# A change to a kernel

A Trainium2 kernel in Tile for eight cores. Each change is traced through the code before it is run; then its result is given, and at the end why.

## The inputs

From the reference program:

~~~python
D_MODEL = 1024
BATCH = 1
SEQ = 512
DEPTH = 2
CHUNK = 64
EPS = 1e-6
ROPE_THETA = 10000.0
A_WIDTH = 512
A_GROUPS = 4
A_GROUP_DIM = A_WIDTH // A_GROUPS
A_BLOCK = 128
B_HEADS = 4
B_HEAD_DIM = 128
B_WIDTH = B_HEADS * B_HEAD_DIM
IDX_HEADS = 8
IDX_DIM = 64
TOPK_MAX = 256
Q_BLOCK = 128
SPLIT_SIZES = (A_WIDTH, A_WIDTH, A_WIDTH,
               B_WIDTH, B_WIDTH, B_WIDTH, B_WIDTH,
               IDX_HEADS * IDX_DIM, IDX_DIM, IDX_HEADS,
               D_MODEL, D_MODEL)
IN_WIDTH = sum(SPLIT_SIZES)
kernel_name = "hybrid_gmlp_dsa_gated_trunk"
_drawn_inputs = setup_float32
def setup_float32(seed: int = 0) -> dict:
    key = jax.random.key(0)
    ks = jax.random.split(key, 16)
    f32 = jnp.float32
    nrm = lambda k, shape, scale: jax.random.normal(k, shape, f32) * scale
    return {
        "x": jax.random.normal(ks[0], (BATCH, SEQ, D_MODEL), f32),
        "norm_g": 1.0 + nrm(ks[1], (DEPTH, D_MODEL), 0.02),
        "w_in": nrm(ks[2], (DEPTH, D_MODEL, IN_WIDTH), D_MODEL ** -0.5),
        "gate_b": nrm(ks[3], (DEPTH, 2, D_MODEL), 0.02),
        "a_ln_g": 1.0 + nrm(ks[4], (DEPTH, A_WIDTH), 0.02),
        "a_ln_b": nrm(ks[5], (DEPTH, A_WIDTH), 0.02),
        "a_ws": nrm(ks[6], (DEPTH, A_GROUPS, A_BLOCK, A_BLOCK), A_BLOCK ** -0.5),
        "a_bs": 1.0 + nrm(ks[7], (DEPTH, A_GROUPS, A_BLOCK), 0.02),
        "q_norm_g": 1.0 + nrm(ks[8], (DEPTH, B_HEAD_DIM), 0.02),
        "k_norm_g": 1.0 + nrm(ks[9], (DEPTH, B_HEAD_DIM), 0.02),
        "w_oa": nrm(ks[10], (DEPTH, A_WIDTH, D_MODEL), A_WIDTH ** -0.5),
        "w_ob": nrm(ks[11], (DEPTH, B_WIDTH, D_MODEL), B_WIDTH ** -0.5),
        "w_out": nrm(ks[12], (DEPTH, D_MODEL, D_MODEL), D_MODEL ** -0.5),
    }
def setup_float32(seed=0):
    import zlib
    import numpy as np
    out = dict(_drawn_inputs(seed))
    spreads = {}
    factors = {'norm_g': 3.473,
     'gate_b': 8.0,
     'a_ln_g': 8.0,
     'a_ln_b': 8.0,
     'a_bs': 8.0,
     'q_norm_g': 8.0,
     'k_norm_g': 8.0}
    for name, (base, spread) in spreads.items():
        noise = np.random.default_rng([zlib.crc32(name.encode()), seed]).standard_normal(out[name].shape)
        drawn = base * np.exp(spread * noise) if base else spread * noise
        out[name] = __import__('jax').numpy.asarray(drawn.astype(out[name].dtype))
    for name, factor in factors.items():
        out[name] = (out[name] * factor).astype(out[name].dtype)
    return out
def setup_inputs():
    return {k: jnp.asarray(v).astype(jnp.bfloat16) for k, v in setup_float32(0).items()}
~~~

## The kernel

This version passes the check below.

~~~python
import numpy as np
import ml_dtypes
import concourse.bass as bass
from concourse import mybir
from concourse.kernels.custom_comms.operand import get_peer_info
from concourse.libnrt import ArmIdentity
AF = mybir.ActivationFunctionType
ALU = mybir.AluOpType
AX = mybir.AxisListType
BF = mybir.dt.bfloat16
F16 = mybir.dt.float16
F32 = mybir.dt.float32
I32 = mybir.dt.int32
EPS = 1e-6
NEG = -1.0e30
NEGT = -1.0e29
GONE = -3.0e38
GROUPS = [list(range(8))]
ROUNDS = 11
OUT = range(0, 8, 2)
C_U, C_V, C_Z, C_BQ, C_BK, C_BV, C_BZ, C_IQ, C_GA, C_GB = (
    0, 512, 1024, 1536, 2048, 2560, 3072, 3584, 4168, 5192)
def input_shard_spec():
    return {"x": (None, ("core_a", "core_b", "hbm"), None)}
def _tables():
    pos = np.arange(512, dtype=np.float32)
    def rope(dim):
        inv = (10000.0 ** (-np.arange(0, dim, 2, dtype=np.float32) / dim)).astype(np.float32)
        ang = pos[:, None] * inv[None, :]
        return np.cos(ang).astype(np.float32), np.sin(ang).astype(np.float32)
    ci, si = rope(64)
    cq, sq = rope(128)
    core = np.zeros((8, 128, 140), np.float32)
    p = np.arange(128)
    f = p % 32
    sgn = np.where((p % 64) < 32, -1.0, 1.0).astype(np.float32)
    for c in range(8):
        rows = slice(64 * c, 64 * c + 64)
        core[c, :, 0:64] = ci[rows, :][:, f].T
        core[c, :, 64:128] = si[rows, :][:, f].T * sgn[:, None]
        core[c, :, 128] = np.where((c % 2 == 0) & (p >= 64), 0.0, 1.0)
        core[c, c // 4, 130] = 1.0
        core[c, :, 131:139] = np.where(np.arange(8) > c, NEG, 0.0)
    rq = np.zeros((128, 2, 4, 64), np.float32)
    for n in range(4):
        rq[:, 0, n, :] = cq[128 * n:128 * n + 128]
        rq[:, 1, n, :] = sq[128 * n:128 * n + 128]
    return core, rq.reshape(128, 512).astype(np.float16)
class InOrder:
    def __init__(self, tc, eng):
        self.tc, self.eng, self.last = tc, eng, None
    def chain(self, ins):
        if self.last is not None:
            after(self.tc, ins, self.last, mybir.DependencyClass.NoSync)
        self.last = ins
    def __getattr__(self, name):
        fn = getattr(self.eng, name)
        def call(*args, **kw):
            i = fn(*args, **kw)
            self.chain(i.ins)
            return i
        return call
def after(tc, later, earlier, kind=mybir.DependencyClass.Sync):
    reason = mybir.DependencyReason.DATA if kind == mybir.DependencyClass.Sync else mybir.DependencyReason.SCHED_ONLY
    tc.add_manual_dep(later, earlier.name, mybir.DependencyInfo(kind, reason))
def kernel(tc, ins, outs):
    nc = tc.nc
    out = outs[0]
    core_np, rq_np = _tables()
    core_t = nc.inline_tensor(core_np, "t_core")
    rq_t = nc.inline_tensor(rq_np, "t_rq")
    pid = nc.sync.partition_id()
    pida = nc.scalar.partition_id()
    V, A, G, T, S = (InOrder(tc, e) for e in (nc.vector, nc.scalar, nc.gpsimd, nc.tensor, nc.sync))
    with tc.sbuf_pool(name="sb", bufs=1) as sb, tc.sbuf_pool(name="wk", bufs=1) as wk, tc.psum_pool(name="ps", bufs=8) as ps:
        def bank(shape, dt=F32, tag="t"):
            return ps.tile(shape, dt, name="bk_" + tag, tag=tag, bufs={"c": 3, "t": 2, "s": 1, "d": 1}[tag])
        def st(shape, dt, name):
            return sb.tile(shape, dt, name=name)
        def bc(ap, shape):
            return ap.to_broadcast(shape)
        G_ = [None]
        def load(t, src):
            i = S.dma_start(out=t, in_=src)
            if G_[0] is not None:
                after(tc, i.ins, G_[0])
        xn = st([64, 1024], BF, "xn")
        load(xn[:], ins["x"][0])
        vec = st([16, 128], BF, "vec")
        sel = st([128, 2, 2, 64], BF, "sel")
        perm = st([128, 2, 2, 32], BF, "perm")
        qkr = st([2, 2, 128], BF, "qkr")
        eyeb = st([128, 128], BF, "eyeb")
        eye16 = st([128, 128], F16, "eye16")
        onesb = st([128, 128], BF, "onesb")
        gbr = st([4, 128], BF, "gbr")
        core = st([128, 140], F32, "core")
        adm = st([128, 8], BF, "adm")
        rq = st([128, 2, 4, 64], F16, "rq")
        W = [{}, {}]
        def weights(l):
            d, w = W[l], ins["w_in"][l]
            rows = "(a p) n -> p a n"
            def tile(key, shape, name=None):
                if key not in d:
                    d[key] = wk.tile(shape, BF, name=name or key)
                return d[key]
            def cols(key, col, n, name=None, o=0, tot=None, ks=slice(0, 8)):
                t = tile(key, [128, 8, tot or n], name)
                load(t[:, ks, o:o + n], w[128 * ks.start:128 * ks.stop, col].rearrange(rows, p=128))
            if l:
                yield lambda: cols("idx", slice(C_IQ + 512, C_IQ + 584), 72, o=512, tot=584)
            n = 512 if l else 584
            for h in range(2):
                yield lambda h=h: cols("idx", slice(C_IQ, C_IQ + n), n, tot=584, ks=slice(4 * h, 4 * h + 4))
                if l == 0 and h == 0:
                    yield lambda: load(vec[0:16, :], ins["norm_g"][:, :].rearrange("l (k p) -> (l k) p", p=128))
            def small0():
                load(core[:], core_t[bass.ds(pid, 1)].rearrange("o p f -> p (o f)"))
                load(qkr[0:1, :, :], ins["q_norm_g"][:, :])
                load(qkr[1:2, :, :], ins["k_norm_g"][:, :])
                for l in range(2):
                    load(gbr[2 * l:2 * l + 2, :], ins["gate_b"][l].rearrange("a n -> (a n)")[bass.ds(pid * 256, 256)].rearrange("(j p) -> j p", p=128))
            if l == 0:
                yield small0
            cv = bass.ds(pid * 128 + (pid + 4) // 8 * (C_BV - C_V + 512) * -1 + C_BV, 128)
            def small():
                load(rq[:], rq_t[:, :].rearrange("p (a n d) -> p a n d", a=2, n=4))
            yield lambda: cols("vq", bass.ds(pid * 128 + C_BQ, 128), 128, o=128, tot=256)
            if l == 0:
                yield small
            def small2():
                t = tile("ws", [64, 4, 128])
                load(t[:], ins["a_ws"][l, :, bass.ds((pid % 2) * 64, 64), :].rearrange("g i j -> i g j"))
                t = tile("row", [1, 1280])
                load(t[:, 768:1280], ins["a_ln_g"][l:l + 1, :])
                load(t[:, 0:512], ins["a_ln_b"][l:l + 1, :])
                load(t[:, 512:768].rearrange("o (g i) -> o g i", g=4), ins["a_bs"][l:l + 1, :, bass.ds((pid % 2) * 64, 64)])
            yield lambda: cols("vq", cv, 128, tot=256)
            yield lambda: cols("uz", bass.ds(pid * 256 + (pid + 6) // 8 * 512 + pid // 4 * 1536, 256), 256)
            yield small2
            yield lambda: cols("g", bass.ds(pid * 256 + C_GA, 256), 256)
            def ow(key, a, b, n):
                t = tile(key, [128, n, 1024], f"{key}{l}")
                load(t[:, a:b, :], ins[key][l, 128 * a:128 * b, :].rearrange(rows, p=128))
            for h in range(2):
                yield lambda h=h: ow("w_oa", 2 * h, 2 * h + 2, 4)
            for h in range(2):
                yield lambda h=h: ow("w_out", h, h + 1, 8)
            for h in range(2):
                yield lambda h=h: ow("w_ob", 2 * h, 2 * h + 2, 4)
            for a, b in ((2, 4), (4, 5), (5, 6), (6, 8)):
                yield lambda a=a, b=b: ow("w_out", a, b, 8)
        todo = [*weights(0), *weights(1)]
        def pump(n, gate):
            G_[0] = gate.ins if isinstance(gate, bass.BassInstruction) else gate
            for _ in range(n):
                if todo:
                    todo.pop(0)()
        pump(6, None)
        V.memset(onesb[:], 1.0)
        G.affine_select(out=eyeb[:], in_=onesb[:], pattern=[[-1, 128]], compare_op=ALU.is_equal, fill=0.0, base=0, channel_multiplier=1)
        G.tensor_copy(out=eye16[:], in_=eyeb[:])
        ones2 = st([128, 256], BF, "ones2")
        V.memset(ones2[:], 1.0)
        G.affine_select(out=sel[:], in_=ones2[:].rearrange("p (a h j) -> p a h j", a=2, h=2), pattern=[[-64, 2], [0, 2], [-1, 64]], compare_op=ALU.is_equal, fill=0.0, base=0, channel_multiplier=1)
        G.affine_select(out=perm[:], in_=ones2[:, 0:128].rearrange("p (a h j) -> p a h j", a=2, h=2), pattern=[[-64, 2], [32, 2], [-1, 32]], compare_op=ALU.is_equal, fill=0.0, base=-32, channel_multiplier=1)
        selb = sel[:].rearrange("p a h j -> p (a h j)")
        permb = perm[:].rearrange("p a h j -> p (a h j)")
        eyeb, eye16, onesb = eyeb[:], eye16[:], onesb[:]
        ones32 = st([64, 128], F32, "ones32")
        V.memset(ones32[:], 1.0)
        ones16 = st([64, 128], BF, "ones16")
        V.memset(ones16[:], 1.0)
        mhalf = st([128, 4], F32, "mhalf")
        V.memset(mhalf[:], -0.5)
        warm = st([128, 512], BF, "warm")
        V.memset(warm[:], 1.0)
        def heat(dst, n, gate=None):
            for i in range(n):
                m = T.matmul(dst, lhsT=warm[:, 0:128], rhs=warm[:, 0:dst.shape[-1]], start=True, stop=True, skip_group_check=True)
                if gate is not None and i == 0:
                    after(tc, m.ins, gate.ins)
        hb = bank([128, 512], tag="s")
        heat(hb[:], 4)
        xT = st([128, 8, 64], F32, "xT")
        x1 = st([128, 8, 64], F32, "x1T")
        pv = bank([128, 16], BF)
        vecT = st([128, 16], F32, "vecT")
        gbh = st([128, 4], F32, "gbh")
        yA = [st([64, 8, 256], BF, f"yA{q}") for q in range(len(OUT))]
        for l in range(2):
            d = W[l]
            def wt(shape, dt, name):
                return wk.tile(shape, dt, name=name)
            kiT = wt([128, 8, 64], F16, "kiT")
            hA = [wt([128, 4, 8, 64], F16, f"hA{q}") for q in range(2)]
            kvA = wt([128, 8, 512], F16, "kvA")
            qvA = wt([128, 8, 128], F16, "qvA")
            g1 = wt([128, 8, 128], F16, "g1")
            g2 = wt([128, 8, 128], F16, "g2")
            shared = [kiT[:], hA[0][:], qvA[:], kvA[:], g1[:], g2[:], hA[1][:]] + ([y[:] for y in yA] if l else [])
            with tc.collective(replica_groups=GROUPS, shared_outs=shared, sems=len(shared)) as cc:
                def send(i, dst, src, pat):
                    n0 = len(nc.cur_bb.bb.instructions)
                    inc = cc.remote_dma_broadcast_einops(dst, src, remote_sem=cc.sems[i], **pat)
                    trig = [t for t in nc.cur_bb.bb.instructions[n0:] if "Trigger" in type(t).__name__][-1]
                    G.chain(trig)
                    cc.wait_inc(cc.sems[i], inc, acquire=[dst])
                    return trig
                GATHER = dict(repeat="R p f -> S p R f")
                hT = wt([128, 8, 64], F16, "hT")
                if l == 0:
                    hi = hT
                    ss = wt([64, 2], F32, "ss")
                    sqj = wt([64, 1024], BF, "sqj")
                    A.activation(out=sqj[:, 0:512], in_=xn[:, 0:512], func=AF.Square, accum_out=ss[:, 0:1])
                    V.scalar_tensor_tensor(out=sqj[:, 512:1024], in0=xn[:, 512:1024], scalar=1.0, in1=xn[:, 512:1024], op0=ALU.mult, op1=ALU.mult, accum_out=ss[:, 1:2])
                    ms = wt([64, 1], F32, "ms")
                    V.tensor_scalar(out=ms[:], in0=ss[:, 1:2], scalar1=1.0 / 1024, scalar2=EPS, op0=ALU.mult, op1=ALU.add)
                    V.scalar_tensor_tensor(out=ms[:], in0=ss[:, 0:1], scalar=1.0 / 1024, in1=ms[:], op0=ALU.mult, op1=ALU.add)
                    rstd = wt([64, 1], F32, "rstd")
                    G.tensor_tensor(out=rstd[:], in0=ms[:], in1=mhalf[0:64, 0:1], op=ALU.pow)
                    heat(hb[:], 6)
                    dg = [wt([64, 64], BF, f"dg{q}") for q in range(2)]
                    V.tensor_scalar(out=dg[0][:], in0=eyeb[0:64, 0:64], scalar1=rstd[:], scalar2=None, op0=ALU.mult)
                    V.scalar_tensor_tensor(out=dg[1][:], in0=eyeb[0:64, 0:64], scalar=rstd[:], in1=dg[0][:], op0=ALU.mult, op1=ALU.subtract)
                    ph = bank([128, 8, 64], tag="c")
                    for k in range(8):
                        for q in range(2):
                            T.matmul(ph[:, k, :], lhsT=xn[:, k * 128:k * 128 + 128], rhs=dg[q][:], start=(q == 0), stop=(q == 1))
                    T.transpose(pv[:, 0:16], vec[0:16, :], eyeb[0:16, 0:16])
                    A.copy(vecT[:, 0:16], pv[:, 0:16])
                    pb = bank([128, 8, 64], BF, tag="c")
                    for k in range(8):
                        T.transpose(pb[:, k, :], xn[:, k * 128:k * 128 + 128], eyeb[0:64, 0:64])
                    pr1 = bank([128, 64])
                    for q in range(2):
                        T.matmul(pr1[:], lhsT=ones16[:], rhs=dg[q][:], start=(q == 0), stop=(q == 1))
                    pgb = bank([128, 4], BF)
                    T.transpose(pgb[:], gbr[:], eyeb[0:4, 0:4])
                    r1b = wt([128, 64], F32, "r1b")
                    A.copy(xT[:], pb[:])
                    A.copy(r1b[:], pr1[:])
                    A.activation(out=gbh[:], in_=pgb[:], func=AF.Copy, scale=0.5)
                    for hf in range(2):
                        o = slice(4 * hf, 4 * hf + 4)
                        V.tensor_tensor(out=hT[:, o, :], in0=ph[:, o, :], in1=bc(vecT[:, o].unsqueeze(2), [128, 4, 64]), op=ALU.mult)
                    send(1, hA[0][:], hT[:, 0:4, :], dict(repeat="R p k i -> S p k R i"))
                    c12 = wt([64, 2], F32, "c12")
                    gr = wt([128, 8, 64], F32, "gr")
                else:
                    hi = wt([128, 8, 64], F16, "hi")
                    sq = wt([128, 8, 64], BF, "sq")
                    xg = wt([128, 8, 64], F32, "xg")
                    hb = bank([128, 512], tag="s")
                    for hf in range(2):
                        o = slice(4 * hf, 4 * hf + 4)
                        A.activation(out=sq[:, o, :], in_=xT[:, o, :], func=AF.Square)
                        V.tensor_tensor(out=hi[:, o, :], in0=xT[:, o, :], in1=gr[:, o, :], op=ALU.mult)
                        G.tensor_tensor(out=xg[:, o, :], in0=xT[:, o, :], in1=gr[:, o, :], op=ALU.mult)
                    heat(hb[:], 2)
                    pss = bank([64, 1])
                    for k in range(8):
                        T.matmul(pss[:], lhsT=sq[:, k, :], rhs=onesb[:, 0:1], start=(k == 0), stop=(k == 7))
                    ms = wt([64, 1], F32, "ms")
                    rstd = wt([64, 1], F32, "rstd")
                    dg = wt([64, 64], F32, "dg")
                    prs = bank([128, 64])
                wi = d["idx"]
                pk = bank([128, 72], tag="c")
                pi = [bank([128, 128], tag="c") for _ in range(2)]
                def proj(h, *bb):
                    for b in bb:
                        for k in range(4 * h, 4 * h + 4):
                            if b == 0:
                                for s in range(2):
                                    T.matmul(pk[64 * s:64 * s + 64, 0:64], lhsT=wi[:, k, 512:576], rhs=hi[:, k, :], start=(k == 0), stop=(k == 7), skip_group_check=True)
                            elif b < 5:
                                T.matmul(pi[b // 3][:, (b - 1) % 2 * 64:(b - 1) % 2 * 64 + 64], lhsT=wi[:, k, 128 * b - 128:128 * b], rhs=hi[:, k, :], start=(k == 0 and b % 2 == 1), stop=(k == 7), skip_group_check=True)
                            else:
                                for s in range(2):
                                    T.matmul(pk[64 * s:64 * s + 64, 64:72], lhsT=hi[:, k, :], rhs=wi[:, k, 576:584], start=False, stop=(k == 7), skip_group_check=True)
                xi = wt([128, 320], F16, "xi")
                t1 = wt([128, 5, 64], F32, "t1")
                t2 = wt([128, 5, 64], F32, "t2")
                qk16 = wt([128, 5, 64], F16, "qk16")
                pkr = bank([128, 64])
                proj(0, 0)
                proj(1, 0)
                qk2 = wt([2, 128], BF, "qk2")
                V.tensor_scalar(out=qk2[:], in0=qkr[:, l, :], scalar1=core[0:2, 130:131], scalar2=None, op0=ALU.mult)
                if l:
                    pump(1, V.tensor_scalar(out=ms[:], in0=pss[:], scalar1=c12[:, 0:1], scalar2=c12[:, 1:2], op0=ALU.mult, op1=ALU.add))
                    G.tensor_tensor(out=rstd[:], in0=ms[:], in1=mhalf[0:64, 0:1], op=ALU.pow)
                gs = wt([128, 128], F32, "gs")
                gt = wt([128, 128], F32, "gt")
                if l == 0:
                    V.tensor_copy(adm[:], core[:, 131:139])
                A.copy(xi[:, 256:320], pk[:, 0:64])
                V.tensor_tensor(out=t1[:, 4, :], in0=pk[:, 0:64], in1=core[:, 0:64], op=ALU.mult)
                if l == 0:
                    proj(0, 1)
                    proj(1, 1)
                T.matmul(pkr[:], lhsT=permb, rhs=xi[:, 256:320], start=True, stop=True)
                V.tensor_tensor(out=t2[:, 4, :], in0=pkr[:], in1=core[:, 64:128], op=ALU.mult)
                if l:
                    V.tensor_scalar(out=dg[:], in0=eyeb[0:64, 0:64], scalar1=rstd[:], scalar2=None, op0=ALU.mult)
                if l:
                    heat(hb[:], 3)
                    T.matmul(prs[:], lhsT=ones32[:], rhs=dg[:], start=True, stop=True)
                    V.tensor_tensor(out=t1[:, 4, :], in0=t1[:, 4, :], in1=t2[:, 4, :], op=ALU.add)
                    prb = wt([128, 64], F32, "prb")
                    iki = V.tensor_tensor(out=qk16[:, 4, :], in0=t1[:, 4, :], in1=prs[:], op=ALU.mult)
                    V.tensor_tensor(out=hT[:, 0:4, :], in0=xg[:, 0:4, :], in1=bc(prs[:].unsqueeze(1), [128, 4, 64]), op=ALU.mult)
                    A.copy(prb[:], prs[:])
                else:
                    iki = ild = V.tensor_tensor(out=qk16[:, 4, :], in0=t1[:, 4, :], in1=t2[:, 4, :], op=ALU.add)
                qs = [slice(0, 2), slice(2, 4)]
                def rope(q, t, src, o):
                    V.tensor_tensor(out=t[:, qs[q], :], in0=src[:, 0:128].rearrange("p (b i) -> p b i", b=2), in1=bc(core[:, o:o + 64].unsqueeze(1), [128, 2, 64]), op=ALU.mult)
                if l:
                    proj(0, 1)
                    proj(0, 2)
                    proj(1, 1)
                else:
                    proj(0, 2)
                proj(1, 2)
                A.copy(xi[:, 0:128], pi[0][:])
                rope(0, t1, pi[0], 0)
                for b in (3, 4):
                    proj(0, b)
                    proj(1, b)
                proj(0, 5)
                proj(1, 5)
                A.copy(xi[:, 128:256], pi[1][:, 0:128])
                iw = wt([128, 8], F32, "iw")
                A.copy(iw[:], pk[:, 64:72])
                rope(1, t1, pi[1], 0)
                send(0, kiT[:], qk16[:, 4, :], GATHER)
                if l:
                    send(1, hA[0][:], hT[:, 0:4, :], dict(repeat="R p k i -> S p k R i"))
                    ild = G.tensor_tensor(out=hT[:, 4:8, :], in0=xg[:, 4:8, :], in1=bc(prb[:].unsqueeze(1), [128, 4, 64]), op=ALU.mult)
                pump(6, ild)
                send(6, hA[1][:], hT[:, 4:8, :], dict(repeat="R p k i -> S p k R i"))
                for q in range(2):
                    pir = bank([128, 128], tag="c")
                    T.matmul(pir[:], lhsT=permb, rhs=xi[:, 128 * q:128 * q + 128], start=True, stop=True)
                    rope(q, t2, pir, 64)
                    V.tensor_tensor(out=qk16[:, qs[q], :], in0=t1[:, qs[q], :], in1=t2[:, qs[q], :], op=ALU.add)
                wd = wt([128, 8, 128], F16, "wd")
                for h in (0, 1, 4, 6):
                    A.activation(out=wd[:, h, :], in_=eye16, func=AF.Copy, scale=iw[:, h:h + 1])
                for e, hs in ((V, (2, 3)), (G, (5, 7))):
                    for h in hs:
                        e.tensor_scalar(out=wd[:, h, :], in0=eye16, scalar1=iw[:, h:h + 1], scalar2=None, op0=ALU.mult)
                pq = [bank([128, 2, 128], tag="t") for _ in range(2)]
                def vqproj(dst, o, rs, first, h):
                    for n in rs:
                        for k in range(4 * h, 4 * h + 4):
                            T.matmul(dst(n), lhsT=hA[h][:, k % 4, 2 * n:2 * n + 2, :].rearrange("p r i -> p (r i)"), rhs=d["vq"][:, k, o:o + 128], start=(k == 0 and n in first), stop=(k == 7), skip_group_check=True)
                order = [(0, 2), (1, 3), (4, 6), (5, 7)]
                rl = wt([128, 8, 256], F16, "rl")
                pS2 = bank([128, 512], tag="s")
                pS = pS2[:, 0:256]
                if l:
                    heat(pS2[:], 1)
                pgs = pS2[:, 256:384]
                T.matmul(pgs, lhsT=onesb[0:2, :], rhs=qk2[:], start=True, stop=True)
                T.matmul(pS[:], lhsT=eyeb, rhs=bc(adm[:].unsqueeze(2), [128, 8, 32]), start=True, stop=False)
                for bi, hs in enumerate(order):
                    psc = bank([128, 2, 256], tag="c" if bi < 3 else "d")
                    s = hs[0] % 2
                    for j, h in enumerate(hs):
                        for kh in range(2):
                            T.matmul(psc[64 * kh:64 * kh + 64, j, :], lhsT=qk16[64 * s:64 * s + 64, h // 2, :],
                                     rhs=kiT[64 * s:64 * s + 64, :, kh::2], start=True, stop=True)
                    if bi % 2 == 0:
                        irl = A.activation(out=rl[:, 2 * bi:2 * bi + 2, :], in_=psc[:], func=AF.Relu)
                    else:
                        irl = V.tensor_scalar(out=rl[:, 2 * bi:2 * bi + 2, :], in0=psc[:], scalar1=0.0, scalar2=None, op0=ALU.max)
                A.copy(gs[:], pgs)
                A.activation(out=gt[:, 0:64], in_=pgs[:, 64:128], func=AF.Copy, scale=-1.0)
                junk1 = wt([128, 1], F32, "junk1")
                A.activation(out=junk1[:], in_=mhalf[:, 0:1], func=AF.Gelu_apprx_tanh)
                vt = bank([128, 2, 512], tag="d")
                pvv = vt[:, 0, :].rearrange("p (n c) -> p n c", n=4)
                ptq = vt[:, 1, :].rearrange("p (n c) -> p n c", n=4)
                def qproj(q, h):
                    vqproj(lambda n: pq[q][:, n % 2, :], 128, range(2 * q, 2 * q + 2), (0, 2), h)
                qproj(0, 0)
                if l == 0:
                    qproj(1, 0)
                for bi in range(4):
                    for j in range(2):
                        T.matmul(pS[:], lhsT=wd[:, order[bi][j], :], rhs=rl[:, 2 * bi + j, :], start=False, stop=(bi == 3 and j == 1))
                if l:
                    qproj(1, 0)
                m8 = wt([128, 128], F32, "m8")
                sw = wt([128, 128], F32, "sw")
                cur = wt([128, 256], F32, "cur")
                def rounds():
                    for r in range(16):
                        src = pS if r == 0 else cur
                        im = V.max(out=m8[:, 8 * r:8 * r + 8], in_=src[:])
                        if r < ROUNDS - 1:
                            V.match_replace(out=cur[:], in_to_replace=m8[:, 8 * r:8 * r + 8], in_values=src[:], imm_value=GONE)
                        yield im
                top = rounds()
                def topk(n):
                    for _ in range(n):
                        im = next(top)
                    return im
                def swap(copy, a, b):
                    for o in range(2):
                        copy(sw[64 * o:64 * o + 64, a:b], m8[64 - 64 * o:128 - 64 * o, a:b])
                def both(n):
                    a = 128 - n
                    V.scalar_tensor_tensor(out=mm[:, a:n], in0=m8[:, a:n], scalar=NEGT, in1=sw[:, a:n][:, ::-1], op0=ALU.max, op1=ALU.max)
                def least(n):
                    V.tensor_reduce(out=thr[:], in_=mm[:, 128 - n:n], axis=AX.X, op=ALU.min)
                rg = wt([128, 2, 4, 2, 64], F16, "rg")
                G.tensor_tensor(out=rg[:, 0], in0=bc(rq[:, 0].unsqueeze(2), [128, 4, 2, 64]), in1=bc(gs[:].rearrange("p (t d) -> p t d", t=2).unsqueeze(1), [128, 4, 2, 64]), op=ALU.mult)
                for t, src in enumerate((gt, gs)):
                    G.tensor_tensor(out=rg[:, 1, :, t, :], in0=rq[:, 1], in1=bc(src[:, 0:64].unsqueeze(1), [128, 4, 64]), op=ALU.mult)
                xq = wt([128, 4, 2, 64], F16, "xq")
                ss4 = wt([128, 4], F32, "ss4")
                junk = wt([128, 128], F32, "junk")
                for q in range(2):
                    qproj(q, 1)
                    for n in range(2):
                        A.activation(out=junk[:], in_=pq[q][:, n, :], func=AF.Square, accum_out=ss4[:, 2 * q + n:2 * q + n + 1])
                    A.copy(xq[:, 2 * q:2 * q + 2].rearrange("p n t d -> p n (t d)"), pq[q][:])
                G.tensor_scalar(out=ss4[:], in0=ss4[:], scalar1=1.0 / 128, scalar2=EPS, op0=ALU.mult, op1=ALU.add)
                rs4 = wt([128, 4], F32, "rs4")
                G.tensor_tensor(out=rs4[:], in0=ss4[:], in1=mhalf[:], op=ALU.pow)
                for h in range(2):
                    vqproj(lambda n: pvv[:, n, :], 0, range(4), (0,), h)
                topk(3)
                u1 = wt([128, 4, 2, 64], F16, "u1")
                u2 = wt([128, 4, 2, 64], F16, "u2")
                V.tensor_tensor(out=u1[:], in0=xq[:], in1=rg[:, 0], op=ALU.mult)
                V.tensor_tensor(out=u2[:], in0=xq[:, :, ::-1, :], in1=rg[:, 1], op=ALU.mult)
                dq = wt([128, 4, 128], F16, "dq")
                for n in range(2):
                    A.activation(out=dq[:, n, :], in_=eye16, func=AF.Copy, scale=rs4[:, n:n + 1])
                for n in range(2, 4):
                    V.tensor_scalar(out=dq[:, n, :], in0=eye16, scalar1=rs4[:, n:n + 1], scalar2=None, op0=ALU.mult)
                gu = [wt([128, 8, 2, 64], F16, f"gu{q}") for q in range(2)]
                def gate(a, pg=None, ks=range(8)):
                    pg = bank([128, 8, 64], tag="c") if pg is None else pg
                    for k in ks:
                        lt = d[("g", "uz")[a // 2]][:, k, a % 2 * 128:a % 2 * 128 + 128]
                        T.matmul(pg[:], lhsT=lt, rhs=hA[k // 4][:, k % 4, :, :], start=(k == 0), stop=(k == 7))
                    return pg
                def evac(a, pg):
                    if a < 2:
                        return A.activation(out=gu[1][:, :, a, :], in_=pg[:], func=AF.Tanh, bias=gbh[:, 2 * l + a:2 * l + a + 1], scale=0.5)
                    return A.copy(gu[0][:, :, a - 2, :], pg[:])
                pw = bank([128, 4, 64], BF)
                for g in range(4):
                    T.transpose(pw[:, g, :], d["ws"][:, g, :], eyeb[0:64, 0:64])
                pg2 = gate(2, ks=range(2))
                wT = wt([128, 4, 64], BF, "wT")
                for n in range(4):
                    for u in (u1, u2):
                        T.matmul(ptq[:, n, :], lhsT=u[:, n].rearrange("p t d -> p (t d)"), rhs=dq[:, n, :], start=(u is u1), stop=(u is u2))
                qv = wt([128, 4, 2, 128], F16, "qv")
                kv = wt([128, 512], F16, "kv")
                sela = vt[:, bass.ds(1 - pida // 4, 1), :].rearrange("p o (n c) -> p (o n) c", n=4)
                A.copy(qv[:], bc(sela.unsqueeze(2), [128, 4, 2, 128]))
                iqt = A.copy(kv[:], vt[:, bass.ds(pida // 4, 1), :].rearrange("p o c -> p (o c)"))
                send(2, qvA[:], qv[:].rearrange("p n t c -> p (n t) c"), dict(rearrange="R p S f -> S p R f"))
                send(3, kvA[:], kv[:], GATHER)
                pump(1, iqt)
                A.activation(out=wT[:], in_=pw[:], func=AF.Copy, scale=core[:, 128:129])
                evac(2, gate(2, pg2, range(2, 8)))
                plg = bank([128, 512])
                T.matmul(plg[:], lhsT=onesb[0:1, :], rhs=d["row"][:, 768:1280], start=True, stop=True)
                psr = bank([1, 256])
                T.matmul(psr[:], lhsT=onesb[:, 0:1], rhs=wT[:].rearrange("p g i -> p (g i)"), start=True, stop=True)
                lng = wt([128, 4, 128], BF, "lng")
                srow = wt([1, 256], F16, "srow")
                A.copy(srow[:], psr[:])
                A.copy(lng[:].rearrange("p g c -> p (g c)"), plg[:])
                pg3 = gate(3)
                kvA4 = kvA[:].rearrange("p r (n c) -> p r n c", n=4)
                gv = [g[:].rearrange("p r (a i) -> p (r a) i", a=2) for g in (g1, g2)]
                vg = wt([128, 512], F32, "vg")
                s1 = wt([128, 4], F32, "s1")
                vsq = wt([128, 512], BF, "vsq")
                vn = wt([128, 512], F32, "vn")
                qo = wt([128, 4, 64], F16, "qo")
                A.copy(qo[:], qvA[:, 0:4, bass.ds(pida % 2 * 64, 64)])
                A.activation(out=vg[:].rearrange("p (r c) -> p r c", r=4), in_=qvA[:, 4:8, :], func=AF.Gelu_apprx_tanh, accum_out=s1[:, 0:1])
                G.tensor_scalar(out=s1[:, 0:1], in0=s1[:, 0:1], scalar1=-1.0 / 512, scalar2=None, op0=ALU.mult)
                A.activation(out=vsq[:], in_=vg[:], func=AF.Square, bias=s1[:, 0:1], accum_out=s1[:, 1:2])
                ig = evac(3, pg3)
                pump(4, ig)
                send(4, g1[:], gu[0][:].rearrange("p s a i -> p s (a i)"), dict(rearrange="R p S f -> S p R f"))
                A.activation(out=vn[:], in_=vg[:], func=AF.Identity, bias=s1[:, 0:1])
                A.activation(out=junk1[:], in_=mhalf[:, 0:1], func=AF.Exp)
                G.tensor_scalar(out=s1[:, 1:2], in0=s1[:, 1:2], scalar1=1.0 / 512, scalar2=EPS, op0=ALU.mult, op1=ALU.add)
                G.tensor_tensor(out=s1[:, 2:3], in0=s1[:, 1:2], in1=mhalf[:, 0:1], op=ALU.pow)
                pm = bank([128, 4, 64])
                T.matmul(pm[:], lhsT=onesb[0:1, :], rhs=d["row"][:, 512:768], start=True, stop=False, skip_group_check=True)
                for g in range(4):
                    T.matmul(pm[:, g, :], lhsT=d["row"][:, 128 * g:128 * g + 128], rhs=srow[:, 64 * g:64 * g + 64], start=False, stop=False, skip_group_check=True)
                pg0 = gate(0, ks=range(5))
                wr = wt([128, 4, 64], F16, "wr")
                G.tensor_scalar(out=wr[:], in0=wT[:], scalar1=s1[:, 2:3], scalar2=None, op0=ALU.mult)
                vn2 = wt([128, 4, 128], F16, "vn2")
                G.tensor_tensor(out=vn2[:], in0=vn[:].rearrange("p (g c) -> p g c", g=4), in1=lng[:], op=ALU.mult)
                ua = wt([128, 4, 64], F32, "ua")
                tu = wt([128, 4, 64], F16, "tu")
                zt = wt([128, 4, 64], F16, "zt")
                usz = wt([128, 4, 64], F32, "usz")
                zs = wt([128, 4, 64], F32, "zs")
                zu = wt([128, 4, 64], F32, "zu")
                L = [bank([128, 2, 512], tag="d")[:, 0, :], bank([128, 512], tag="c")[:]]
                def logits(*hps):
                    for hp in hps:
                        for j in range(2):
                            T.matmul(L[hp][64 * j:64 * j + 64, :], lhsT=qo[:, 2 * hp + j, :], rhs=kvA[:, 4 + 2 * hp + j, :], start=True, stop=False, skip_group_check=True)
                def select():
                    for hp in range(2):
                        for kh in range(2):
                            T.matmul(L[hp][:, kh::2], lhsT=selb[:, 128 * kh:128 * kh + 128], rhs=mb[:], start=False, stop=(kh == 1), skip_group_check=True)
                mix = wt([128, 4, 64], F32, "mix")
                mm = wt([128, 128], F32, "mm")
                thr = wt([128, 1], F32, "thr")
                miss = wt([128, 1], BF, "miss")
                nmiss = wt([1, 1], I32, "nmiss")
                pmiss = pS2[0:1, 384:385]
                n = 8 * ROUNDS
                topk(ROUNDS - 4)
                edge = wt([128, 1], F32, "edge")
                for o in range(2):
                    V.tensor_copy(edge[64 * o:64 * o + 64, :], m8[64 - 64 * o:128 - 64 * o, 128 - n:129 - n])
                topk(1)
                V.scalar_tensor_tensor(out=miss[:], in0=edge[:], scalar=NEGT, in1=m8[:, n - 1:n], op0=ALU.max, op1=ALU.is_le)
                T.matmul(pmiss, lhsT=miss[:], rhs=onesb[:, 0:1], start=True, stop=True)
                swap(V.tensor_copy, 128 - n, n)
                logits(0, 1)
                mb = wt([128, 256], BF, "mb")
                def mask():
                    return V.tensor_scalar(out=mb[:], in0=pS[:], scalar1=thr[:], scalar2=NEG, op0=ALU.is_lt, op1=ALU.mult)
                both(n)
                V.tensor_copy(nmiss[:], pmiss)
                least(n)
                imb = mask()
                gate(0, pg0, range(5, 7))
                select()
                more = nc.values_load(nmiss[:], engines=[mybir.EngineType.DVE, mybir.EngineType.PE], min_val=0, max_val=128, skip_runtime_bounds_check_because="a count of 128 flags")
                held = V.last, T.last
                with tc.If(more != 0):
                    V.last = T.last = None
                    for r in range(ROUNDS, 16):
                        V.match_replace(out=cur[:], in_to_replace=m8[:, 8 * r - 8:8 * r], in_values=cur[:], imm_value=GONE)
                        V.max(out=m8[:, 8 * r:8 * r + 8], in_=cur[:])
                    swap(V.tensor_copy, 0, 128)
                    both(128)
                    least(128)
                    logits(0, 1)
                    mask()
                    select()
                V.last, T.last = held
                T.matmul(pS2[0:1, 385:386], lhsT=onesb[:, 0:1], rhs=onesb[:, 0:1], start=True, stop=True)
                gate(0, pg0, range(7, 8))
                pg1 = gate(1, ks=range(3))
                for g in range(4):
                    T.matmul(pm[:, g, :], lhsT=vn2[:, g, :], rhs=wr[:, g, :], start=False, stop=True, skip_group_check=True)
                gate(1, pg1, range(3, 6))
                sc = 128 ** -0.5
                P = wt([128, 2, 512], F16, "P")
                mx = wt([128, 2], F32, "mx")
                nb = wt([128, 2], F32, "nb")
                zz = wt([128, 2], F32, "zz")
                rz = wt([128, 2], F32, "rz")
                ya = wt([128, 4, 64], F16, "ya")
                m1 = wt([128, 8, 64], F16, "m1")
                def gated(dst, p, a, hf):
                    o = slice(4 * hf, 4 * hf + 4)
                    return V.scalar_tensor_tensor(out=dst[:, o, :], in0=gv[1][:, 8 * a + 4 * hf:8 * a + 4 * hf + 4, :], scalar=1.0, in1=p, op0=ALU.add, op1=ALU.mult)
                gu_, gz, gbz = (gv[0][:, 4 * i:4 * i + 4, :] for i in range(3))
                A.activation(out=zt[:], in_=gz, func=AF.Tanh, scale=0.5)
                A.activation(out=zs[:], in_=gbz, func=AF.Tanh, scale=0.5)
                A.activation(out=ua[:], in_=gu_, func=AF.Square)
                evac(0, pg0)
                G.tensor_tensor(out=usz[:], in0=gu_, in1=gz, op=ALU.mult)
                G.tensor_tensor(out=zu[:], in0=zs[:], in1=gbz, op=ALU.mult)
                G.tensor_tensor(out=zs[:], in0=zu[:], in1=gbz, op=ALU.add)
                for hp in range(2):
                    V.reduce_max(out=mx[:, hp:hp + 1], in_=L[hp], axis=AX.X)
                    V.tensor_scalar(out=nb[:, hp:hp + 1], in0=mx[:, hp:hp + 1], scalar1=-sc, scalar2=None, op0=ALU.mult)
                V.scalar_tensor_tensor(out=ua[:], in0=ua[:], scalar=1.0 / 0.044715, in1=gu_, op0=ALU.add, op1=ALU.mult)
                V.scalar_tensor_tensor(out=mix[:], in0=zt[:], scalar=1.0, in1=pm[:], op0=ALU.add, op1=ALU.mult)
                for hp in range(2):
                    A.activation(out=P[:, hp, :], in_=L[hp], func=AF.Exp, scale=sc, bias=nb[:, hp:hp + 1], accum_out=zz[:, hp:hp + 1])
                dz = wt([128, 2, 128], F16, "dz")
                PT = wt([128, 2, 4, 128], F16, "PT")
                po = bank([128, 4, 64], tag="s")
                yb = wt([128, 4, 64], F16, "yb")
                pt = {}
                def turn(hp):
                    pt[hp] = bank([128, 4, 128], F16)
                    for n in range(4):
                        T.transpose(pt[hp][:, n, :], P[:, hp, 128 * n:128 * n + 128], eye16)
                turn(0)
                gate(1, pg1, range(6, 8))
                A.activation(out=tu[:], in_=ua[:], func=AF.Tanh, scale=(2.0 / np.pi) ** 0.5 * 0.044715)
                igt = evac(1, pg1)
                pump(6 if l == 0 else 3, igt)
                send(5, g2[:], gu[1][:].rearrange("p s a i -> p s (a i)"), dict(rearrange="R p S f -> S p R f"))
                V.tensor_copy(PT[:, 0], pt[0][:])
                V.reciprocal(out=rz[:, 0:1], in_=zz[:, 0:1])
                turn(1)
                V.scalar_tensor_tensor(out=usz[:], in0=tu[:], scalar=1.0, in1=usz[:], op0=ALU.add, op1=ALU.mult)
                V.tensor_copy(PT[:, 1], pt[1][:])
                V.reciprocal(out=rz[:, 1:2], in_=zz[:, 1:2])
                V.scalar_tensor_tensor(out=ya[:], in0=mix[:], scalar=1.0 / 64, in1=usz[:], op0=ALU.mult, op1=ALU.mult)
                for hp in range(2):
                    A.activation(out=dz[:, hp, :], in_=eyeb, func=AF.Copy, scale=rz[:, hp:hp + 1])
                if l == 0:
                    G.tensor_tensor(out=gr[:], in0=bc(vecT[:, 8:16].unsqueeze(2), [128, 8, 64]), in1=bc(r1b[:].unsqueeze(1), [128, 8, 64]), op=ALU.mult)
                    G.tensor_tensor(out=c12[:, 1:2], in0=rstd[:], in1=rstd[:], op=ALU.mult)
                    G.tensor_scalar(out=c12[:, 0:1], in0=c12[:, 1:2], scalar1=1.0 / 1024, scalar2=None, op0=ALU.mult)
                    G.tensor_scalar(out=c12[:, 1:2], in0=c12[:, 1:2], scalar1=EPS, scalar2=None, op0=ALU.mult)
                poa = bank([128, 8, 64], tag="c")
                for h in range(4):
                    for n in range(4):
                        T.matmul(po[:, h, :], lhsT=kvA4[:, h, n, :], rhs=PT[:, h // 2, n, 64 * (h % 2):64 * (h % 2) + 64], start=(h == 0 and n == 0), stop=(n == 3), skip_group_check=True)
                rzb = bank([128, 2, 128])
                for b in range(8):
                    if b == 2:
                        T.matmul(rzb[:], lhsT=onesb, rhs=dz[:], start=True, stop=True)
                    for k in range(4):
                        T.matmul(poa[:, b, :], lhsT=d["w_oa"][:, k, 128 * b:128 * b + 128], rhs=ya[:, k, :], start=(k == 0), stop=(k == 3))
                V.tensor_tensor(out=zs[:], in0=zs[:], in1=rzb[:].rearrange("p a (h i) -> p (a h) i", h=2), op=ALU.mult)
                V.scalar_tensor_tensor(out=yb[:], in0=po[:], scalar=1.0 / 32, in1=zs[:], op0=ALU.mult, op1=ALU.mult)
                for hf in range(2):
                    gated(m1, poa[:, 4 * hf:4 * hf + 4, :], 0, hf)
                pob = [bank([128, 4, 64]) for _ in range(2)]
                m2 = wt([128, 8, 64], F16, "m2")
                for hf in range(2):
                    for b in range(4):
                        for k in range(4):
                            T.matmul(pob[hf][:, b, :], lhsT=d["w_ob"][:, k, 512 * hf + 128 * b:512 * hf + 128 * b + 128], rhs=yb[:, k, :], start=(k == 0), stop=(k == 3))
                    gated(m2, pob[hf][:], 1, hf)
                    V.tensor_tensor(out=m2[:, 4 * hf:4 * hf + 4, :], in0=m2[:, 4 * hf:4 * hf + 4, :], in1=m1[:, 4 * hf:4 * hf + 4, :], op=ALU.add)
                if l == 0:
                    px = [bank([128, 4, 64], tag="c") for _ in range(2)]
                    def outp(kk, bb):
                        for b in bb:
                            for k in kk:
                                T.matmul(px[b // 4][:, b % 4, :], lhsT=d["w_out"][:, k, 128 * b:128 * b + 128], rhs=m2[:, k, :], start=(b % 4 == 0 and k == 0), stop=(k == 7), skip_group_check=True)
                    outp(range(4), range(8))
                    outp(range(4, 6), range(8))
                    for hf in range(2):
                        outp(range(6, 8), range(4 * hf, 4 * hf + 4))
                        V.scalar_tensor_tensor(out=x1[:, 4 * hf:4 * hf + 4, :], in0=px[hf][:], scalar=8.0, in1=xT[:, 4 * hf:4 * hf + 4, :], op0=ALU.mult, op1=ALU.add)
                    xT = x1
                else:
                    ids = [ArmIdentity(k, n=512) for k in range(512)]
                    place = {(a.node_id_4, a.logical): a.pa for a in ids}
                    to = {int(a): get_peer_info(a.pa, place[a.node_id_4, a.logical - a.logical % 8]) for a in ids}
                    yT = wt([128, 8, 64], BF, "yT")
                    px = [bank([128, 2, 64], tag=tag) for tag in "cccs"]
                    yo = []
                    def outy(q, kk):
                        for b in range(2):
                            for k in kk:
                                T.matmul(px[q][:, b, :], lhsT=d["w_out"][:, k, 128 * (OUT[q] + b):128 * (OUT[q] + b) + 128], rhs=m2[:, k, :], start=(b == 0 and k == 0), stop=(k == 7), skip_group_check=True)
                    def added(q):
                        o = slice(OUT[q], OUT[q] + 2)
                        V.scalar_tensor_tensor(out=yT[:, o, :], in0=px[q][:], scalar=8.0, in1=xT[:, o, :], op0=ALU.mult, op1=ALU.add)
                    def rows(q):
                        py = bank([64, 256], BF)
                        for b in range(2):
                            T.transpose(py[:, 128 * b:128 * b + 128], yT[:, OUT[q] + b, :], eyeb)
                        yo.append(wt([64, 256], BF, f"yo{q}"))
                        V.tensor_copy(yo[q][:], py[:])
                    for q in range(3):
                        outy(q, range(4))
                    outy(0, range(4, 8))
                    added(0)
                    outy(1, range(4, 8))
                    rows(0)
                    added(1)
                    outy(2, range(4, 8))
                    rows(1)
                    added(2)
                    outy(3, range(8))
                    rows(2)
                    added(3)
                    rows(3)
                    for q in range(len(OUT)):
                        for arm in tc.SwitchCoreId([mybir.EngineType.Pool], n=512):
                            me = arm.logical % 8
                            p = to[int(arm)]
                            if q == 0:
                                for j in range(len(OUT)):
                                    cc.remote_dma(yA[j][:, me, :], yo[j][:], remote_sem=cc.sems[7 + j], pid=p.peer_pid, routing_id=p.peer_routing_id, dma_engine_mask=p.peer_dma_mask)
                            if me == 0:
                                total = sum(bin(to[int(arm) // 8 * 8 + i].peer_dma_mask).count("1") for i in range(8))
                                cc.wait_inc(cc.sems[7 + q], total, acquire=[yA[q][:]])
        S.last = None
        with tc.If(pid == 0):
            for y, b in zip(yA, OUT):
                S.dma_start(out=out[0, :, 128 * b:128 * b + 256].rearrange("(r i) c -> i r c", r=8), in_=y[:])
~~~

## The check

Each version is built for the chip and then run in the instruction-level simulator with its race detector on. The run must end, and the outputs must be finite and agree with the reference within bounds. A version can fail by a data race, a semaphore race, a deadlock, NaN or inf, wrong values, a read of memory that it has not written, or a refusal by the build. The simulator fills memory that was never written with NaN and refuses most reads of bytes that still belong to an earlier tile. Tile gives a tile its slot at its first write; tiles of one tag take their slots in the order in which the code first writes them, while other ready work may be reordered; a deadlock over slots is found when the kernel is built. The race detector takes semaphore waits and drains, with what follows from them, as order. Queue order serves between TensorE's matmuls and transposes, except in the row-tile case below; on another engine it does not order a compute instruction's write after an earlier compute instruction's read, whatever the distance. It also counts as data races, when nothing orders them, two engines on one PSUM bank and 32-partition quadrant, reads included; two matmuls from different row tiles of one tiling mode into one bank and quadrant; and two Pool instructions in which different Q7 cores both read or both write the same 16 partitions, the cores being counted from each operand's start partition. A wait on an engine's compute instruction covers its earlier compute instructions. Most reads of SBUF or PSUM bytes last written under another tensor's name are refused, padding included.

## Change 1, to the kernel above

~~~diff
--- before.py
+++ after.py
@@ -130,8 +130,8 @@
             if l == 0:
                 yield small
             def small2():
-                t = tile("ws", [64, 4, 128])
-                load(t[:], ins["a_ws"][l, :, bass.ds((pid % 2) * 64, 64), :].rearrange("g i j -> i g j"))
+                t = tile("ws", [128, 2, 128])
+                load(t[:].rearrange("(g i) t j -> g i (t j)", g=4), ins["a_ws"][l, :, bass.ds((pid % 2) * 64, 64), :].rearrange("g (i t) j -> g i (t j)", t=2))
                 t = tile("row", [1, 1280])
                 load(t[:, 768:1280], ins["a_ln_g"][l:l + 1, :])
                 load(t[:, 0:512], ins["a_ln_b"][l:l + 1, :])
@@ -457,9 +457,9 @@
                     if a < 2:
                         return A.activation(out=gu[1][:, :, a, :], in_=pg[:], func=AF.Tanh, bias=gbh[:, 2 * l + a:2 * l + a + 1], scale=0.5)
                     return A.copy(gu[0][:, :, a - 2, :], pg[:])
-                pw = bank([128, 4, 64], BF)
-                for g in range(4):
-                    T.transpose(pw[:, g, :], d["ws"][:, g, :], eyeb[0:64, 0:64])
+                pw = bank([128, 2, 128], BF)
+                for t in range(2):
+                    T.transpose(pw[:, t, :], d["ws"][:, t, :], eyeb)
                 pg2 = gate(2, ks=range(2))
                 wT = wt([128, 4, 64], BF, "wT")
                 for n in range(4):
@@ -473,7 +473,7 @@
                 send(2, qvA[:], qv[:].rearrange("p n t c -> p (n t) c"), dict(rearrange="R p S f -> S p R f"))
                 send(3, kvA[:], kv[:], GATHER)
                 pump(1, iqt)
-                A.activation(out=wT[:], in_=pw[:], func=AF.Copy, scale=core[:, 128:129])
+                A.activation(out=wT[:].rearrange("p g (i t) -> p t (g i)", t=2), in_=pw[:], func=AF.Copy, scale=core[:, 128:129])
                 evac(2, gate(2, pg2, range(2, 8)))
                 plg = bank([128, 512])
                 T.matmul(plg[:], lhsT=onesb[0:1, :], rhs=d["row"][:, 768:1280], start=True, stop=True)
~~~

### Trace

1. The hunks, in order.
 - `small2`: tile `ws` goes from `[64, 4, 128]` to `[128, 2, 128]` BF. The load's SBUF side becomes `t[:].rearrange("(g i) t j -> g i (t j)", g=4)`, and its DRAM side `"g (i t) j -> g i (t j)"`.
 - `pw`: `[128, 4, 64]` becomes `[128, 2, 128]` BF, tag "t". Four transposes with a 64-row identity become two with the full `eyeb`.
 - `wT` evacuation: the output view becomes `"p g (i t) -> p t (g i)"`.
 - No semaphore or tag changes.

2. Space. `ws` was 4·128·2 = 1024 bytes per partition and is now 2·128·2 = 512. `pw` was 4·64·2 = 512 bytes and is now 2·128·2 = 512, inside one 2 KiB bank. Nothing grows.

3. DRAM side of the load. After the `bass.ds((pid % 2) * 64, 64)` slice, g has stride 128·128 = 16384 elements, count 4. Row i' has stride 256, count 32, and (t j) is one run of 256. Intended row: 64·(pid%2) + 2i' + t. First: g=0, i'=0, t=0 gives row 0 of the half. Middle: g=2, i'=5, t=1 gives row 11. Last: g=3, i'=31, t=1 gives row 63. All are in bounds. Since 32·256 = 8192 is not 16384, g and i' cannot fuse into one dimension here.

4. Evacuation indices, supposing the load lands as meant. Partition 32g+i' of `ws` holds row 2i'+t, so `pw[j, t, 32g+i']` is that element transposed. The `wT` view has g at stride 64 and i' at stride 2; 32·2 = 64, so (g i) is one stride-2 run of 128 with t at step 1. For g=2, i'=5, t=1 the write goes to column 2·64+11 = 139, which is `wT[j, 2, 11]`. For g=3, i'=31, t=1 it is 255. The mapping is right, and the scale `core[:, 128:129]` still goes by partition j. Suspicion of a permuted `wT` closes on this view.

5. Transposes. `d["ws"][:, t, :]` is 128 partitions by 128, `eyeb` is 128 by 128 BF, and the BF output has unit step and even runs of 128. Each pair therefore fills an aligned word, as the Trainium skill's PSUM page asks. Both write one bank from one full row tile, and `A.copy`-type reading waits through Tile's dependency on `pw`. `eyeb` is written by `G.affine_select` long before. No race arises here.

6. SBUF side of the load. One row of the tile is 256 elements. The view gives g: step 32 rows, count 4; i: step 1 row, count 32; then 256 contiguous elements. Does a non-leading dimension step partitions? Yes: i steps whole partitions. The Trainium skill's DMA page, in its rules for kernel authors, says such a pattern builds and runs but mis-addresses: the partition comes from dim 0 alone, and later steps run inside that partition's row. Its exemption is for a destination walked through a DGE shape register; the printed load is an ordinary `S.dma_start`.

7. Following that rule. Dim 0 reaches partitions 0, 32, 64 and 96. For i'=0, 512 bytes land correctly. For i'=1 the bytes go 512 further along the same partition, past the end of the 512-byte tile row. For i'=31 they start at 31·512 = 15872, far into other tiles of pool `wk`. Partitions 1–31, 33–63, 65–95 and 97–127 of `ws` receive nothing.

8. Could the two dimensions fuse on the SBUF side? There g's step is exactly 32 rows, so [row, 128] is possible for that side alone. Step 3 shows that the source cannot fuse, so if both sides must keep equal shapes, g and i stay apart. Whether the builder normalises each side separately is not visible in the printed lines. That leaves room for a pass.

9. Consequence. The first reader of `ws` is `T.transpose(pw[:, t, :], d["ws"][:, t, :], eyeb)`, which reads all 128 partitions. Under step 7 only four rows are written, so the read meets bytes never written or left by another tile. The stray writes also put `ws` bytes into neighbouring tiles, and later reads there would be refused as another tensor's data.

10. The other loads in `small2` (`row`) keep one-partition destinations and are untouched. Layer 1 uses the same `small2` with l=1, so it meets the same fault.

11. Forecast. Index algebra, space and engine rules hold. The riskiest new access is the load's `"(g i) t j -> g i (t j)"` destination, and nothing printed closes it. By the stated DMA rule the transposes read unwritten partitions first; NaN would follow, and wrong values only behind that. A pass remains possible if the two partition dimensions are flattened or addressed flat.

Verdict before the run: it reads memory that it has not written, or goes out of bounds (chance of passing: 45 in 100).

### Result

The version read memory that it had not written, or went out of bounds.

~~~text
concourse.bass_interp.WorkerFailure: Worker process crashed during simulation: 1 (exit code 1), 2 (exit code 1), 3 (exit code 1), 4 (exit code 1), 5 (exit code 1), 6 (exit code 1), 7 (exit code 1), 8 (exit code 1)
Worker 1 raised ValueError: ws_327: access pattern [[8192, 4], [1, 8192]] at element offset 0, with 2-byte elements, spans bytes [0, 16384) of each partition, counted from the tensor's first byte there, but the tensor's bytes there are [0, 512). On trn2 a run past the end does not wrap into the next partition: it lands on whatever is allocated after the tensor in the same one. Keep the access inside the tensor, or allocate one tensor that covers the whole range
(The other workers' errors are in this exception's `raised`, and on stderr.)
~~~

## Trying a fix

Steps 6 and 7 found this. In `ws_327`, `[[8192, 4], [1, 8192]]` is four partitions 32 rows apart, each given 32 runs of 256 elements: 16384 bytes against 512. The repair tried puts contiguous partitions in dim 0, with one load per g, each on 32 partitions.

~~~diff
--- before.py
+++ after.py
@@ -132,5 +132,6 @@
             def small2():
                 t = tile("ws", [128, 2, 128])
-                load(t[:].rearrange("(g i) t j -> g i (t j)", g=4), ins["a_ws"][l, :, bass.ds((pid % 2) * 64, 64), :].rearrange("g (i t) j -> g i (t j)", t=2))
+                for g in range(4):
+                    load(t[32 * g:32 * g + 32, :, :], ins["a_ws"][l, g, bass.ds((pid % 2) * 64, 64), :].rearrange("(i t) j -> i t j", t=2))
                 t = tile("row", [1, 1280])
                 load(t[:, 768:1280], ins["a_ln_g"][l:l + 1, :])
~~~

Each load now writes 32 consecutive partitions of 256 elements, and the four together fill all 128, so no run passes byte 512. Row 2i+t of group g reaches partition 32g+i, which is what the `wT` view expects. Space is unchanged. The new risk is three more DMAs per layer on the sync queue, with the same gate and slot wait, and a partial first write such as `row` already has. Chance of passing: 90 in 100.

The patched version passed the check.

The pass confirms the four loads and, within the check's bounds, the row mapping that the patch kept from the change; it was not run on a chip. The patch cures the fault: each destination steps partitions in dim 0 alone, and its later dimensions stay inside the 512-byte row. The two full-identity transposes and the stride-2 `wT` view remain. What it gives up is the single `ws` load, now four per layer. `small2` serves both layers, so no other place needs mending.

## Why change 1 failed

The deciding rule is on the Trainium skill's DMA page: the partition comes from dim 0 alone, and later steps stay in that partition. Before the change, `"g i j -> i g j"` put i on dim 0 of the 64-partition tile, and g and j stayed inside each partition's row.

On a chip the data would go astray too: the DMA page reports such data, measured on trn2, landing in unrelated SBUF bytes. The printed load shows no shape register walking the destination, the page's exemption. This kernel on a chip: not run.

The trace in hindsight. The forecast was right. Step 6 decided it, and step 7's byte arithmetic agrees with the message. Step 11's "the transposes read unwritten partitions first" is false, and the NaN it expects is never reached: the message stops at the load's own span, before any reader is named. Step 9's unwritten transpose operand and stray bytes are a consequence that was not run. Step 8 rightly left open how the builder normalises the views. The message settles it: g stays apart, while i merges with the run. That also closes the pass left open in steps 8 and 11. Step 4's mapping is borne out by the patched version, which keeps the `wT` view and passes.

To carry over. When a DMA's SBUF tile is repacked by splitting its partition axis, write out [step, count] per dimension and check that only dim 0 steps partitions. Then compare the later dimensions' span with the tile's bytes per partition.
